# A change to a kernel

A Trainium2 kernel in Tile. Each change is traced through the code before it is run; then its result is given, and at the end why.

## The inputs

From the reference program:

~~~python
D_MODEL = 1024
BATCH = 1
SEQ = 1024
DEPTH = 1
MEM_LEN = 256
N_MLSTM_HEADS = 4
MLSTM_HEAD_DIM = 128
MLSTM_WIDTH = N_MLSTM_HEADS * MLSTM_HEAD_DIM
CONV_WIDTH = 4
MLSTM_CHUNK = 128
N_DIFF_HEADS = 4
DIFF_QK_DIM = 64
DIFF_V_DIM = 2 * DIFF_QK_DIM
DIFF_WIDTH = N_DIFF_HEADS * DIFF_V_DIM
Q_BLOCK = 128
N_MEM_HEADS = 4
MEM_HEAD_DIM = 128
MEM_WIDTH = N_MEM_HEADS * MEM_HEAD_DIM
MIX_WIDTH = MLSTM_WIDTH + DIFF_WIDTH + MEM_WIDTH
IN_WIDTHS = (MLSTM_WIDTH, MLSTM_WIDTH, MLSTM_WIDTH,
             2 * N_DIFF_HEADS * DIFF_QK_DIM, 2 * N_DIFF_HEADS * DIFF_QK_DIM, DIFF_WIDTH, DIFF_WIDTH,
             MEM_WIDTH, MEM_WIDTH)
IN_WIDTH = 4608
NORM_EPS = 1e-6
kernel_name = 'hybrid_mlstm_diffattn_memxattn'
_first_inputs = setup_inputs
_narrow_inputs = setup_inputs
~~~

The reference program's inputs, by name, type and shape:

~~~text
x: float32 [1, 1024, 1024]
mem: float32 [1, 256, 1024]
norm_g: float32 [1, 1024]
w_in: float32 [1, 1024, 4608]
conv_w: float32 [1, 4, 512]
conv_b: float32 [1, 512]
wq_m: float32 [1, 4, 128, 128]
wk_m: float32 [1, 4, 128, 128]
wv_m: float32 [1, 4, 128, 128]
w_if: float32 [1, 1536, 8]
b_if: float32 [1, 8]
mnorm_g: float32 [1, 512]
skip_m: float32 [1, 512]
lam_q1: float32 [1, 64]
lam_k1: float32 [1, 64]
lam_q2: float32 [1, 64]
lam_k2: float32 [1, 64]
dnorm_g: float32 [1, 512]
mem_norm_g: float32 [1, 1024]
w_mem_kv: float32 [1, 1024, 1024]
w_out: float32 [1, 1536, 1024]
final_g: float32 [1024]
~~~

## The kernel

This version passes the check below. Parts that the changes do not touch are left out, as marked.

~~~python
from contextlib import ExitStack
import concourse.bass as bass
import concourse.tile as tile
from concourse import mybir
from concourse.masks import make_identity
from concourse._compat import with_exitstack
F32 = mybir.dt.float32
F32R = mybir.dt.float32r
BF16 = mybir.dt.bfloat16
AF = mybir.ActivationFunctionType
ALU = mybir.AluOpType
AX = mybir.AxisListType
P = 128
S = 1024
D = 1024
NB = 8
H = 4
EPS = 1e-6
NEG = -1.0e30
LAM_INIT = 0.2
CS = float(P) ** -0.5
POOL_LO = ("wkm0", "wkm1")
BUFS = {"h": 16, "w": 8, "g": 5, "qk": 14, "vd": 4, "p": 4, "pT": 2}
WIDE = ("qk",)
C_XM, C_OM, C_ZM, C_QD, C_KD, C_VD, C_ZD, C_QC, C_ZC = [512 * i for i in range(9)]
@with_exitstack
def hybrid_layer(ctx: ExitStack, tc: tile.TileContext, x, mem, norm_g, w_in, conv_w, conv_b, wq_m, wk_m,
                 wv_m, w_if, b_if, mnorm_g, skip_m, lam_q1, lam_k1, lam_q2, lam_k2, dnorm_g, mem_norm_g,
                 w_mem_kv, w_out, final_g, out):
    nc = tc.nc
    act, dve, pool, pe = nc.scalar, nc.vector, nc.gpsimd, nc.tensor
    load = nc.sync.dma_start
    store = nc.sync.dma_start
    x, mem, w_in, w_mem_kv, w_out, out = x[0], mem[0], w_in[0], w_mem_kv[0], w_out[0], out[0]
    cst = ctx.enter_context(tc.tile_pool(name="cst", bufs=1))
    sm = ctx.enter_context(tc.tile_pool(name="sm", bufs=3))
    ps = ctx.enter_context(tc.tile_pool(name="ps", bufs=2, space=bass.MemoryType.PSUM))
    dr = ctx.enter_context(tc.tile_pool(name="dr", bufs=1, space=bass.MemoryType.DRAM))
    big = ctx.enter_context(tc.tile_pool(name="big", bufs=1))
    def slot(tag, name, dt=F32, n=1024):
        tile_ = big.tile([P, max(n, 1032) if tag in WIDE else n], dt, tag=tag, bufs=BUFS[tag], name=name)
        return tile_[:, :n] if tag in WIDE else tile_
    def half(name):
        return slot("g", name, n=512)
    def pj(name):
        return ps.tile([P, 512], F32, tag="pj", name=name)
    def po(name):
        return ps.tile([P, 512], F32, tag="o", name=name)
    def pbig(name):
        return ps.tile([P, 1024], F32, tag="s", name=name)
    act.preload_act_table_set("natural_log_exp_and_others")
    ident = cst.tile([P, P], F32, name="ident")
    make_identity(nc, ident)
    identb = cst.tile([P, P], BF16, name="identb")
    dve.tensor_copy(out=identb, in_=ident)
    maskb = cst.tile([P, P], BF16, name="maskb")
    dve.memset(maskb, 0.0)
    pool.affine_select(out=maskb, in_=maskb, pattern=[[-1, P]], compare_op=ALU.is_ge, fill=NEG, base=0,
                       channel_multiplier=1)
    mhalf = cst.tile([P, 8], F32, name="mhalf")
    dve.memset(mhalf, -0.5)
    def rsqrt_mean(dst, ssq, n, width, tag):
        t = sm.tile([P, 8], F32, tag="rs", name=f"rs_{tag}")
        dve.tensor_scalar(out=t[:, :width], in0=ssq, scalar1=1.0 / n, scalar2=EPS, op0=ALU.mult, op1=ALU.add)
        pool.tensor_tensor(out=dst, in0=t[:, :width], in1=mhalf[:, :width], op=ALU.pow)
    def split(dst_hi, dst_lo, src):
        act.activation(dst_hi, src, AF.Copy)
        dve.tensor_tensor(out=dst_lo, in0=src, in1=dst_hi.bitcast(F32), op=ALU.subtract)
    def split_w(hi, lo, raw, lo_eng=None):
        pool.tensor_scalar(out=hi, in0=raw, scalar1=1.0, scalar2=0.0, op0=ALU.mult, op1=ALU.add)
        (lo_eng or dve).tensor_tensor(out=lo, in0=raw, in1=hi.bitcast(F32), op=ALU.subtract)
    def sigmoid(dst, src, tmp):
        act.activation(tmp, src, AF.Exp, scale=-1.0)
        act.activation(tmp, tmp, AF.Ln, bias=1.0)
        act.activation(dst, tmp, AF.Exp, scale=-1.0)
    stream, raws = [], {}
    def plan_w(src, c0, tag, wide=False, wtag="w", rtag="w"):
        v = src.rearrange("(k p) c -> p k c", p=P)
        for g in range(2 if wide else 1):
            ap = v[:, 4 * g:4 * g + 4, c0:c0 + 256] if wide else v[:, :, c0:c0 + P]
            stream.append((f"{tag}{g}" if wide else tag, ap, 4 if wide else 8, wtag, rtag))
    for h in range(H):
        plan_w(w_mem_kv, h * P, f"wkm{h}")
    for cg in range(2):
        plan_w(w_mem_kv, 512 + 256 * cg, f"wvm{cg}", True, "qk")
    for h in range(H):
        plan_w(w_in, C_QC + h * P, f"wqc{h}")
        plan_w(w_in, C_ZC + h * P, f"wzc{h}")
    for h in range(H):
        plan_w(w_in, C_XM + h * P, f"wxm{h}")
    for cg in range(2):
        plan_w(w_in, C_OM + 256 * cg, f"wom{cg}", True)
    for h in range(H):
        plan_w(w_in, C_ZM + h * P, f"wzm{h}")
    for cg in range(2):
        plan_w(w_in, C_VD + 256 * cg, f"wvd{cg}", True)
    for n_, h in (("q", 0), ("k", 0), ("q", 1), ("k", 1), ("z", 0), ("q", 2), ("k", 2), ("z", 1), ("q", 3), ("k", 3), ("z", 2),
                  ("z", 3)):
        plan_w(w_in, {"q": C_QD, "k": C_KD, "z": C_ZD}[n_] + h * P, f"w{n_}d{h}")
    def fetch_w(n):
        while len(raws) < min(n, len(stream)):
            tag, ap, kk, _, rtag = stream[len(raws)]
            raw = raws[tag] = slot(rtag, f"{tag}r")
            load(out=raw.rearrange("p (k c) -> p k c", k=kk), in_=ap)
    def load_w(tag):
        i = [e[0] for e in stream].index(tag)
        fetch_w(i + 1 + {"wzc0": 1, "wqc1": 1, "wzc1": 0}.get(tag, 2))
        kk, wtag = stream[i][2:4]
        hi, lo = [slot(wtag, f"{tag}{part}", F32R) for part in range(2)]
        split_w(hi, lo, raws[tag], pool if tag in POOL_LO else None)
        return [v.rearrange("p (k c) -> p k c", k=kk) for v in (hi, lo)]
    def load_w256(tag):
        return [load_w(f"{tag}{g}") for g in range(2)]
    def hT_ap(t, k, part, c0, n):
        return hT[t, k // 2, part][:, k % 2, c0:c0 + n]
    def proj_T_steps(w, t, tag):
        acc = pj(tag)
        n = 0
        for k in range(8):
            for wp, hp in ((0, 0), (0, 1), (1, 0)):
                pe.matmul(acc, lhsT=w[wp][:, k, :], rhs=hT_ap(t, k, hp, 0, 512), start=n == 0, stop=n == 23)
                n += 1
                yield
        return acc
    def run(steps):
        while True:
            try:
                next(steps)
            except StopIteration as e:
                return e.value
    def proj_T(w, t, tag):
        return run(proj_T_steps(w, t, tag))
    def proj_N(w2, b, tag):
        acc = pj(tag)[:, :256]
        n = 0
        for k in range(8):
            for hp, wp in ((0, 0), (0, 1), (1, 0)):
                pe.matmul(acc, lhsT=hT_ap(b // 4, k, hp, (b % 4) * P, P), rhs=w2[k // 4][wp][:, k % 4, :],
                          start=n == 0, stop=n == 23)
                n += 1
        return acc
    Y = dr.tile([NB, P, 12, P], F32, name="Yd")
    def store_y(kt, t, ap):
        store(out=Y[4 * t:4 * t + 4, :, kt, :].rearrange("b p s -> p b s"),
              in_=ap.rearrange("p (b s) -> p b s", b=4))
    def norm_transpose(src, blocks, g_, tag, sink):
        gbc, gsrc = g_
        for b in blocks:
            xt = slot("p", f"{tag}x{b}")
            load(out=xt, in_=src[b * P:(b + 1) * P, :])
            if b == 0 and gsrc is not None:
                load(out=gbc, in_=gsrc[0].partition_broadcast(P))
            xn = slot("pT", f"{tag}n{b}")
            ssq = sm.tile([P, 1], F32, tag="ssq", name=f"{tag}ssq{b}")
            act.activation(xn, xt, AF.Square, accum_out=ssq)
            rstd = sm.tile([P, 1], F32, tag="rstd", name=f"{tag}rstd{b}")
            rsqrt_mean(rstd, ssq, D, 1, f"{tag}{b}")
            dve.scalar_tensor_tensor(out=xn, in0=xt, scalar=rstd, in1=gbc, op0=ALU.mult, op1=ALU.mult)
            pt = pbig(f"{tag}pt{b}")
            for k in range(8):
                pe.transpose(out=pt[:, k * P:(k + 1) * P], in_=xn[:, k * P:(k + 1) * P], identity=ident)
            for k0, kk, dhi, dlo in sink(b):
                split(dhi, dlo, pt[:, k0 * P:(k0 + kk) * P].rearrange("p (k t) -> p k t", k=kk))
    mT = [[slot("vd", f"mT{g}{part}", F32R).rearrange("p (k m) -> p k m", k=4) for part in range(2)]
          for g in range(2)]
    hT = {}
    for t in range(2):
        for kp in range(4):
            for part in range(2):
                hT[t, kp, part] = slot("h", f"hT{t}{kp}{part}", F32R).rearrange("p (k t) -> p k t", k=2)
    def m_sink(b):
        return [[4 * g, 4] + [mT[g][part][:, :, b * P:(b + 1) * P] for part in range(2)] for g in range(2)]
    def x_sink(b):
        c = slice((b % 4) * P, (b % 4 + 1) * P)
        return [[2 * kp, 2] + [hT[b // 4, kp, part][:, :, c] for part in range(2)] for kp in range(4)]
    mgbc = slot("qk", "mgbc")
    gbc = slot("qk", "gbc")
    norm_transpose(mem, range(2), (mgbc, mem_norm_g), "m", m_sink)
    kmh = slot("qk", "kmh", F32R).rearrange("p (h m) -> p h m", h=H)
    kml = slot("qk", "kml", F32R).rearrange("p (h m) -> p h m", h=H)
    vm = slot("qk", "vm").rearrange("p (b c) -> p b c", b=2)
    def km_head(h):
        w = load_w(f"wkm{h}")
        acc = pj(f"km{h}")[:, :256]
        n = 0
        for k in range(8):
            for wp, mp_ in ((0, 0), (0, 1), (1, 0)):
                pe.matmul(acc, lhsT=w[wp][:, k, :], rhs=mT[k // 4][mp_][:, k % 4, :], start=n == 0, stop=n == 23)
                n += 1
        split(kmh[:, h, :], kml[:, h, :], acc)
    def vm_cols(cg):
        w2 = load_w256(f"wvm{cg}")
        for b in range(2):
            acc = pj(f"vm{cg}{b}")[:, :256]
            n = 0
            for k in range(8):
                for mp_, wp in ((0, 0), (0, 1), (1, 0)):
                    pe.matmul(acc, lhsT=mT[k // 4][mp_][:, k % 4, b * P:(b + 1) * P],
                              rhs=w2[k // 4][wp][:, k % 4, :], start=n == 0, stop=n == 23)
                    n += 1
            act.activation(vm[:, b, cg * 256:(cg + 1) * 256], acc, AF.Copy)
    wcomb = cst.tile([P, 64], F32, name="wcomb")
    wqk = []
    def gate_weights():
        wif = half("wif")[:, :96].rearrange("p (g c) -> p g c", g=12)
        load(out=wif, in_=w_if[0].rearrange("(g p) c -> p g c", p=P))
        wsrc, wt = slot("p", "wsrc"), slot("pT", "wt")
        pc = po("wcp")
        both = slot("qk", "wqk", F32R)
        wqk.extend(both[:, i * 512:i * 512 + 512].rearrange("p (h e) -> p h e", h=H) for i in range(2))
        for g, src in enumerate((wq_m, wk_m, wv_m)):
            half_ = slice((g % 2) * 512, (g % 2) * 512 + 512)
            raw, wT = wsrc[:, half_], wt[:, half_]
            load(out=raw.rearrange("p (h e) -> p h e", h=H), in_=src[0].rearrange("h d e -> d h e"))
            pt = po(f"wtp{g}")
            for h in range(H):
                pe.transpose(out=pt[:, h * P:(h + 1) * P], in_=raw[:, h * P:(h + 1) * P], identity=ident)
            act.activation(wT, pt, AF.Copy)
            if g == 1:
                for h in range(H):
                    for i in range(2):
                        pe.matmul(pc[:, h * 8:h * 8 + 8], lhsT=wt[:, i * 512 + h * P:i * 512 + (h + 1) * P],
                                  rhs=wif[:, 4 * i + h, :], start=i == 0, stop=i == 1)
                pq = po("wqkp")
                for h in range(H):
                    pe.matmul(pq[:, h * P:(h + 1) * P], lhsT=wt[:, h * P:(h + 1) * P],
                              rhs=wt[:, 512 + h * P:512 + (h + 1) * P], start=True, stop=True)
                act.activation(raw, pq, AF.Copy, scale=CS)
                split(both[:, :512], both[:, 512:], raw)
        for h in range(H):
            pe.matmul(pc[:, 32 + h * 8:40 + h * 8], lhsT=wt[:, h * P:(h + 1) * P], rhs=wif[:, 8 + h, :], start=True,
                      stop=True)
        dve.tensor_copy(out=wcomb, in_=pc[:, :64])
    qc, szc = {}, {}
    wc_ = {}
    def cross_weights(h):
        qc[h] = slot("qk", f"qch{h}", F32R), slot("qk", f"qcl{h}", F32R)
        szc[h] = slot("qk", f"szc{h}", n=1032)[:, :1024]
        wc_[h] = load_w(f"wqc{h}"), load_w(f"wzc{h}")
    def cross_proj(h, t):
        (qh, ql), sz = qc[h], szc[h]
        c = slice(t * 512, t * 512 + 512)
        split(qh[:, c], ql[:, c], proj_T(wc_[h][0], t, f"qc{h}{t}"))
        acc = proj_T(wc_[h][1], t, f"zc{h}{t}")
        sigmoid(sz[:, c], acc, sz[:, c])
        dve.tensor_tensor(out=sz[:, c], in0=acc, in1=sz[:, c], op=ALU.mult)
    def cross_core(h, t):
        (qh, ql), sz = qc[h], szc[h]
        sc = pbig(f"sc{h}{t}").rearrange("p (b m) -> p b m", b=4)
        for b in range(4):
            tok = slice((4 * t + b) * P, (4 * t + b + 1) * P)
            for n, (a_, b_) in enumerate(((qh, kmh), (qh, kml), (ql, kmh))):
                pe.matmul(sc[:, b, :], lhsT=a_[:, tok], rhs=b_[:, h, :], start=n == 0, stop=n == 2)
        nb = sm.tile([P, 4], F32, tag="cnb", name=f"cnb{h}{t}")
        dve.tensor_reduce(out=nb, in_=sc, op=ALU.max, axis=AX.X)
        dve.tensor_scalar(out=nb, in0=nb, scalar1=-CS, scalar2=None, op0=ALU.mult)
        pr = slot("p", f"cp{h}{t}").rearrange("p (b m) -> p b m", b=4)
        sums = sm.tile([P, 4], F32, tag="csum", name=f"csum{h}{t}")
        for b in range(4):
            act.activation(pr[:, b, :], sc[:, b, :], AF.Exp, scale=CS, bias=nb[:, b:b + 1],
                           accum_out=sums[:, b:b + 1])
        dve.reciprocal(out=sums, in_=sums)
        for b in range(4):
            pool.tensor_scalar(out=pr[:, b, :], in0=pr[:, b, :], scalar1=sums[:, b:b + 1], scalar2=0.0,
                               op0=ALU.mult, op1=ALU.add)
        pT = [slot(t_, f"cpT{t_}{h}{t}", F32R).rearrange("p (m s) -> p m s", m=2) for t_ in ("p", "pT")]
        for m in range(2):
            pt = po(f"cpt{h}{t}{m}")
            for b in range(4):
                pe.transpose(out=pt[:, b * P:(b + 1) * P], in_=pr[:, b, m * P:(m + 1) * P], identity=ident)
            split(pT[0][:, m, :], pT[1][:, m, :], pt)
        acc = po(f"oc{h}{t}")
        for m in range(2):
            for n, (a_, b_) in enumerate(((vmh, 0), (vml, 0), (vmh, 1))):
                pe.matmul(acc, lhsT=a_[:, m, h * P:(h + 1) * P], rhs=pT[b_][:, m, :], start=m == 0 and n == 0,
                          stop=m == 1 and n == 2)
        c = slice(t * 512, t * 512 + 512)
        dve.tensor_tensor(out=sz[:, c], in0=acc, in1=sz[:, c], op=ALU.mult)
        store_y(4 + h, t, sz[:, c])
    def x_block(b):
        norm_transpose(x, (b,), (gbc, norm_g if b == 0 else None), "x", x_sink)
    km_head(0)
    km_head(1)
    x_block(0)
    km_head(2)
    x_block(1)
    km_head(3)
    x_block(2)
    vm_cols(0)
    x_block(3)
    vm_cols(1)
    cross_weights(0)
    x_block(4)
    cross_proj(0, 0)
    x_block(5)
    cross_weights(1)
    x_block(6)
    cross_proj(1, 0)
    x_block(7)
    vmh = slot("qk", "vmh", F32R).rearrange("p (b c) -> p b c", b=2)
    vml = slot("qk", "vml", F32R).rearrange("p (b c) -> p b c", b=2)
    split_w(vmh, vml, vm, pool)
    mn = cst.tile([P, H], F32, name="mn")
    sk = cst.tile([P, H], F32, name="sk")
    cb = cst.tile([P, H], F32, name="cb")
    cw = cst.tile([P, 4, H], F32, name="cw")
    bif = cst.tile([P, 8], F32, name="bif")
    load(out=mn, in_=mnorm_g[0].rearrange("(h p) -> p h", p=P))
    load(out=sk, in_=skip_m[0].rearrange("(h p) -> p h", p=P))
    load(out=cb, in_=conv_b[0].rearrange("(h p) -> p h", p=P))
    for k in range(4):
        load(out=cw[:, k, :], in_=conv_w[0][k].rearrange("(h p) -> p h", p=P))
    load(out=bif, in_=b_if[0].partition_broadcast(P))
    dnc = cst.tile([P, H], F32, name="dnc")
    load(out=dnc, in_=dnorm_g[0].rearrange("(h p) -> p h", p=P))
    dve.tensor_scalar(out=dnc, in0=dnc, scalar1=1.0 - LAM_INIT, scalar2=None, op0=ALU.mult)
    lamt = slot("p", "lamt")
    lamv = lamt[:, :256].rearrange("p (i e) -> p i e", i=4)
    for i, v in enumerate((lam_q1, lam_k1, lam_q2, lam_k2)):
        load(out=lamv[:, i, :], in_=v[0].partition_broadcast(P))
    nlam = cst.tile([P, 1], F32, name="nlam")
    lt = lamt[:, 256:384].rearrange("p (i e) -> p i e", i=2)
    ls = cst.tile([P, 2], F32, name="ls")
    for i in range(2):
        dve.tensor_tensor(out=lt[:, i, :], in0=lamv[:, 2 * i, :], in1=lamv[:, 2 * i + 1, :], op=ALU.mult)
    dve.tensor_reduce(out=ls, in_=lt, op=ALU.add, axis=AX.X)
    act.activation(ls, ls, AF.Exp)
    dve.tensor_tensor(out=nlam, in0=ls[:, 1:2], in1=ls[:, 0:1], op=ALU.subtract)
    dve.tensor_scalar(out=nlam, in0=nlam, scalar1=LAM_INIT, scalar2=None, op0=ALU.subtract)
    gate_weights()
    cross_proj(0, 1)
    cross_proj(1, 1)
    for h in range(H):
        if h > 1:
            cross_weights(h)
            for t in range(2):
                cross_proj(h, t)
        for t in range(2):
            cross_core(h, t)
    lo64, hi64 = slice(0, 64), slice(64, 128)
    QA, KA, KB, od_, ssq_, zg = {}, {}, {}, {}, {}, {}
    wd_ = {}
    def diff_w(tag):
        if tag not in wd_:
            wd_[tag] = load_w(tag)
        return wd_[tag]
    DW = ["wqd0", "wkd0", "wqd1", "wkd1", "wzd0", "wqd2", "wkd2", "wzd1", "wqd3", "wkd3", "wzd2", "wzd3"]
    def diff_w2(tag):
        w = diff_w(tag)
        i = DW.index(tag) + 1
        if i < len(DW):
            diff_w(DW[i])
        return w
    def proj_steps(h):
        w = diff_w2(f"wqd{h}")
        q = QA[h] = [slot("qk", f"QA{h}{m}", F32R) for m in range(2)]
        for t in range(2):
            c = slice(t * 512, t * 512 + 512)
            acc = yield from proj_T_steps(w, t, f"qd{h}{t}")
            for m, src, oth in ((0, lo64, hi64), (1, hi64, lo64)):
                act.activation(q[m][src, c], acc[src], AF.Copy, scale=0.125)
                dve.scalar_tensor_tensor(out=q[m][oth, c], in0=acc[src], scalar=0.125, in1=q[m][src, c].bitcast(F32),
                                         op0=ALU.mult, op1=ALU.subtract)
        w = diff_w2(f"wkd{h}")
        ka = KA[h] = [slot("qk", f"KA{h}{m}", F32R) for m in range(2)]
        kb = KB[h] = [slot("qk", f"KB{h}{m}", F32R) for m in range(2)]
        for t in range(2):
            c = slice(t * 512, t * 512 + 512)
            acc = yield from proj_T_steps(w, t, f"kd{h}{t}")
            for m, src, oth in ((0, lo64, hi64), (1, hi64, lo64)):
                for dst in (src, oth):
                    act.activation(ka[m][dst, c], acc[src], AF.Copy)
                for dst in (src, oth):
                    dve.tensor_tensor(out=kb[m][dst, c], in0=acc[src], in1=ka[m][src, c].bitcast(F32),
                                      op=ALU.subtract)
    def z_steps(h):
        w = diff_w2(f"wzd{h}")
        for t in (1, 0):
            acc = yield from proj_T_steps(w, t, f"zd{h}{t}")
            sg = zg[h, t] = half(f"szd{h}{t}")
            sigmoid(sg, acc, sg)
            dve.scalar_tensor_tensor(out=sg, in0=acc, scalar=dnc[:, h:h + 1], in1=sg, op0=ALU.mult, op1=ALU.mult)
    bk = {}
    def scores(h, j, m):
        if h not in od_:
            od_[h] = slot("qk", f"od{h}", n=1032)[:, :1024].rearrange("p (b c) -> p b c", b=NB)
            ssq_[h] = sm.tile([P, NB], F32, tag="dssq", name=f"dssq{h}")
        n = (j + 1) * P
        if m == 0:
            bk[h, j] = [sm.tile([P, 2], F32, tag=tg, name=f"{tg}{h}{j}") for tg in ("dnb", "dsum")] + [[]]
        nb, sums, pp = bk[h, j][:3]
        sc = pbig(f"ds{h}{j}{m}")
        lhs = QA[h][m][:, j * P:(j + 1) * P]
        for c0 in range(0, n, 512):
            w_ = min(512, n - c0)
            last = c0 + w_ == n
            pe.matmul(sc[:, c0:c0 + w_], lhsT=lhs, rhs=KA[h][m][:, c0:c0 + w_], start=True, stop=False)
            pe.matmul(sc[:, c0:c0 + w_], lhsT=lhs, rhs=KB[h][m][:, c0:c0 + w_], start=False, stop=not last)
            if last:
                pe.matmul(sc[:, n - P:n], lhsT=identb, rhs=maskb, start=False, stop=True)
        dve.tensor_reduce(out=nb[:, m:m + 1], in_=sc[:, :n], op=ALU.max, axis=AX.X, negate=True)
        p_ = slot("p", f"dp{h}{j}{m}")
        act.activation(p_[:, :n], sc[:, :n], AF.Exp, bias=nb[:, m:m + 1], accum_out=sums[:, m:m + 1])
        pp.append(p_)
        if m:
            rec = sm.tile([P, 3], F32, tag="drec", name=f"drec{h}{j}")
            bk[h, j].append(rec)
            dve.reciprocal(out=rec[:, :2], in_=sums)
            dve.scalar_tensor_tensor(out=rec[:, 2:3], in0=rec[:, 1:2], scalar=nlam, in1=sums[:, 0:1], op0=ALU.mult,
# ... lines 410 to 412 left out
    def turn(h, j):
        pp = bk[h, j][2]
        pT = slot("pT", f"dpT{h}{j}")
        bk[h, j].append(pT)
        for g in range(0, j + 1, 4):
            cnt = min(4, j + 1 - g)
            pt = po(f"dpt{h}{j}{g}")
            for i in range(cnt):
                pe.transpose(out=pt[:, i * P:(i + 1) * P], in_=pp[0][:, (g + i) * P:(g + i + 1) * P], identity=ident)
            if g:
                dve.tensor_copy(out=pT[:, g * P:(g + cnt) * P], in_=pt[:, :cnt * P])
            else:
                act.activation(pT[:, g * P:(g + cnt) * P], pt[:, :cnt * P], AF.Copy)
    def values(h, j):
        rec, pT = bk[h, j][3:]
        od, ssq = od_[h], ssq_[h]
        acc = po(f"dov{h}{j}")[:, :P]
        for i in range(j + 1):
            pe.matmul(acc, lhsT=pT[:, i * P:(i + 1) * P], rhs=vd[h][:, i, :], start=i == 0, stop=i == j)
        dve.tensor_scalar(out=od[:, j, :], in0=acc, scalar1=rec[:, 0:1], scalar2=None, op0=ALU.mult)
        sq = sm.tile([P, P], F32, tag="dsq", name=f"dsq{h}{j}", bufs=2)
        act.activation(sq, acc, AF.Square, scale=rec[:, 0:1], accum_out=ssq[:, j:j + 1])
    def diff_norm(h, ts):
        od = od_[h]
        b0, b1 = 4 * ts[0], 4 * ts[-1] + 4
        rstd = sm.tile([P, NB], F32, tag="drstd", name=f"drstd{h}{b0}")
        rsqrt_mean(rstd[:, b0:b1], ssq_[h][:, b0:b1], P, b1 - b0, f"d{h}{b0}")
        for j in range(b0, b1):
            pool.tensor_scalar(out=od[:, j, :], in0=od[:, j, :], scalar1=rstd[:, j:j + 1], scalar2=0.0,
                               op0=ALU.mult, op1=ALU.add)
    def diff_out(h, ts):
        for t in ts:
            sg = zg[h, t]
            pt = po(f"dot{h}{t}")
            for i in range(4):
                pe.transpose(out=pt[:, i * P:(i + 1) * P], in_=od_[h][:, 4 * t + i, :], identity=ident)
            dve.tensor_tensor(out=sg, in0=pt, in1=sg, op=ALU.mult)
            store_y(8 + h, t, sg)
    def vd_block(cg, b, w2):
        acc = proj_N(w2, b, f"vd{cg}{b}")
        act.activation(vd[2 * cg][:, b, :], acc[:, :P], AF.Copy)
        dve.tensor_copy(out=vd[2 * cg + 1][:, b, :], in_=acc[:, P:])
    SOd = [dr.tile([P, 512], F32, name=f"SOd{b}") for b in range(NB)]
    def om_cols(cg):
        w2 = load_w256(f"wom{cg}")
        for b in range(NB):
            acc = proj_N(w2, b, f"om{cg}{b}")
            so = half(f"so{cg}{b}")[:, :256]
            sigmoid(so, acc, so)
            store(out=SOd[b][:, cg * 256:(cg + 1) * 256], in_=so)
    xm, xcv = [], []
    for h in range(H):
        xm.append(slot("qk" if h < 3 else "vd", f"xm{h}"))
        xcv.append(slot("qk" if h < 3 else "vd", f"xcv{h}"))
    wkm, wvm = slot("qk", "wkm"), slot("qk", "wvm")
    wkc = wkm[:, :544].rearrange("p (h e) -> p h e", h=H)
    wvc = wvm[:, :544].rearrange("p (h e) -> p h e", h=H)
    SG = half("SG").rearrange("p (b k c) -> p b k c", b=NB, k=8)
    def mlstm_weights():
        pool.tensor_scalar(out=wkc[:, :, :P], in0=ident.unsqueeze(1).broadcast_to([P, H, P]), scalar1=1.0, scalar2=0.0,
                           op0=ALU.mult, op1=ALU.add)
        load(out=wvc[:, :, :P], in_=wv_m[0].rearrange("h d e -> d h e"))
        for i, dst in enumerate((wkc, wvc)):
            pool.tensor_scalar(out=dst[:, :, P:], in0=wcomb[:, 32 * i:32 * i + 32].rearrange("p (h c) -> p h c", h=H),
                               scalar1=1.0, scalar2=0.0, op0=ALU.mult, op1=ALU.add)
    QKd = dr.tile([NB, P, 2, H, P], F32, name="QKd")
    KVd = dr.tile([NB, P, 1032], F32, name="KVd")
    SZd = [dr.tile([4, P, 512], F32, name=f"SZd{t}") for t in range(2)]
    def xm_proj(h):
        w = load_w(f"wxm{h}")
        for t in range(2):
            act.activation(xm[h][:, t * 512:(t + 1) * 512], proj_T(w, t, f"xm{h}{t}"), AF.Copy)
        xc = xcv[h]
        act.activation(xc, xm[h], AF.Identity, scale=cw[:, 3, h:h + 1], bias=cb[:, h:h + 1])
        for k in range(3):
            d = 3 - k
            dve.scalar_tensor_tensor(out=xc[:, d:], in0=xm[h][:, :S - d], scalar=cw[:, k, h:h + 1], in1=xc[:, d:],
                                     op0=ALU.mult, op1=ALU.add)
        sg = slot("p", f"xsg{h}")
        sigmoid(sg, xc, sg)
        dve.tensor_tensor(out=xc, in0=xc, in1=sg, op=ALU.mult)
    def qk_head(h):
        xh, xl = slot("qk", f"xh{h}", F32R), slot("qk", f"xl{h}", F32R)
        split(xh, xl, xcv[h])
        store(out=QKd[:, :, 1, h, :].rearrange("b p s -> p b s"), in_=xcv[h].rearrange("p (b s) -> p b s", b=NB))
        tmp = slot("qk", f"qkt{h}")
        for t in range(2):
            c = slice(t * 512, t * 512 + 512)
            acc = po(f"qk{h}{t}")
            for n, (a_, b_) in enumerate(((0, xh), (0, xl), (1, xh))):
                pe.matmul(acc, lhsT=wqk[a_][:, h, :], rhs=b_[:, c], start=n == 0, stop=n == 2)
            act.activation(tmp[:, c], acc, AF.Copy)
        store(out=QKd[:, :, 0, h, :].rearrange("b p s -> p b s"), in_=tmp.rearrange("p (b s) -> p b s", b=NB))
    def kv_block(b):
# ... lines 507 to 510 left out
        sgv = SG[:, b].rearrange("p (s g h) c -> p s g h c", s=2, g=2)
        pk = [po(f"ka{b}{g}")[:, :272].rearrange("p (h c) -> p h c", h=2) for g in range(2)]
        pv = pbig(f"vb{b}")
        for h in range(H):
            pe.matmul(pk[h // 2][:, h % 2, :], lhsT=xcv[h][:, tok], rhs=wkc[:, h, :], start=True, stop=True)
        for h in range(H):
            o = (h // 2) * 512 + (h % 2) * 136
            pe.matmul(pv[:, o:o + 136], lhsT=xm[h][:, tok], rhs=wvc[:, h, :], start=True, stop=True)
        vb = pv.rearrange("p (g r) -> p g r", g=2)[:, :, :272].rearrange("p g (h c) -> p g h c", h=2)
        for g in range(2):
            act.activation(kv[:, g * 256:(g + 1) * 256].rearrange("p (h c) -> p h c", h=2), pk[g][:, :, :P], AF.Copy)
            dve.tensor_copy(out=sgv[:, 0, g], in_=pk[g][:, :, P:])
        dve.tensor_copy(out=v4, in_=vb[:, :, :, :P])
        dve.tensor_copy(out=sgv[:, 1], in_=vb[:, :, :, P:])
        store(out=KVd[b], in_=kv)
    RBd = dr.tile([NB, 2, H, P], F32, name="RBd")
    DCd = dr.tile([H, NB], F32, name="DCd")
    dec = cst.tile([P, H, NB], F32, name="dec")
    colA = cst.tile([P, NB, H], F32, name="colA")
    colW = cst.tile([P, NB, H], F32, name="colW")
    colE = cst.tile([P, NB, H], F32, name="colE")
    def gates():
        G = cst.tile([P, NB, 8], F32, name="G")
        dve.tensor_reduce(out=G, in_=SG.rearrange("p b k c -> p b c k"), op=ALU.add, axis=AX.X)
        dve.tensor_tensor(out=G, in0=G, in1=bif.unsqueeze(1).broadcast_to([P, NB, 8]), op=ALU.add)
        LF = cst.tile([P, NB, H], F32, name="LF")
        L2 = cst.tile([P, NB, H], F32, name="L2")
        act.activation(L2, G[:, :, 4:], AF.Abs)
        act.activation(L2, L2, AF.Exp, scale=-1.0)
        act.activation(L2, L2, AF.Ln, bias=1.0)
        dve.tensor_scalar(out=LF, in0=G[:, :, 4:], scalar1=0.0, scalar2=None, op0=ALU.min)
        dve.tensor_tensor(out=LF, in0=LF, in1=L2, op=ALU.subtract)
        pf, pi = pbig("pf"), pbig("pi")
        for b in range(NB):
            pe.transpose(out=pf[0:H, b * P:(b + 1) * P], in_=LF[:, b, :], identity=ident)
        for b in range(NB):
            pe.transpose(out=pi[0:H, b * P:(b + 1) * P], in_=G[:, b, 0:H], identity=ident)
        rb, rA = slot("vd", "rb"), slot("vd", "rA")
        rM, rd = slot("p", "rM"), slot("p", "rd")
        rneg, rint = slot("p", "rneg"), slot("p", "rint")
        cs_ = slot("pT", "cs")
        rows = lambda a: a[0:H]
        chk = lambda a: a[0:H].rearrange("p (b s) -> p b s", b=NB)
# ... lines 554 to 558 left out
        dve.tensor_tensor(out=rows(rA), in0=pi[0:H], in1=rows(rb), op=ALU.subtract)
        act.activation(chk(rneg)[:, 1:, 0], chk(rb)[:, :NB - 1, P - 1], AF.Copy)
        dve.tensor_tensor_scan(out=rows(rM), data0=rows(rneg), data1=rows(rA), initial=0.0, op0=ALU.add, op1=ALU.max)
        mp = cst.tile([H, NB], F32, name="mp")
        pool.memset(mp, 0.0)
        dve.tensor_tensor(out=mp[:, 1:], in0=chk(rb)[:, :NB - 1, P - 1], in1=chk(rM)[:, :NB - 1, P - 1], op=ALU.add)
        dve.tensor_tensor(out=chk(rint), in0=mp.unsqueeze(2).broadcast_to([H, NB, P]), in1=chk(rM), op=ALU.subtract)
        act.activation(rows(rint), rows(rint), AF.Exp)
        act.activation(rows(rd), rows(rM), AF.Copy, scale=-1.0)
        for g, row in enumerate((rd, rint)):
            store(out=RBd[:, g].rearrange("b h s -> h b s"), in_=chk(row))
        decr = cst.tile([H, NB], F32, name="decr")
        dve.tensor_copy(out=decr, in_=chk(rint)[:, :, P - 1])
        store(out=DCd, in_=decr)
        load(out=dec, in_=DCd.partition_broadcast(P))
        act.activation(cs_[0:H], rows(rA), AF.Copy)
        dve.tensor_tensor(out=cs_[32:32 + H].rearrange("p (b s) -> p b s", b=NB), in0=chk(rA),
                          in1=chk(rM)[:, :, P - 1:P].broadcast_to([H, NB, P]), op=ALU.subtract)
        dve.tensor_tensor(out=cs_[64:64 + H], in0=rows(rb), in1=rows(rM), op=ALU.add)
        pcol = pbig("pcol")
        for b in range(NB):
            pe.transpose(out=pcol[:, b * P:b * P + 96], in_=cs_[0:96, b * P:(b + 1) * P], identity=ident[0:96, 0:96])
        pcv = pcol.rearrange("p (b s) -> p b s", b=NB)
        dve.tensor_copy(out=colA, in_=pcv[:, :, 0:H])
# ... lines 583 to 595 left out
    def zm_head(h):
        w = load_w(f"wzm{h}")
        for t in range(2):
            acc = proj_T(w, t, f"zm{h}{t}")
            sg = half(f"szm{h}{t}")
            sigmoid(sg, acc, sg)
            dve.tensor_tensor(out=sg, in0=acc, in1=sg, op=ALU.mult)
            store(out=SZd[t][:, :, h * P:(h + 1) * P].rearrange("b p s -> p b s"),
                  in_=sg.rearrange("p (b s) -> p b s", b=4))
    hs = lambda a, h, o=0, n=P, st=P: a[:, o + h * st:o + h * st + n]
    ymr_ = {}
    ct_ = {-1: None}
    uu, cl_, so_ = {}, {}, {}
    def chunk_load(c):
        kv = slot("qk", f"kvc{c}", n=1032)
        load(out=kv, in_=KVd[c])
        t1 = slot("qk", f"t1{c}")
        load(out=t1, in_=QKd[c].rearrange("p g h s -> p (g h s)"))
        rbc = slot("qk", f"rbc{c}")
        load(out=rbc, in_=RBd[c].rearrange("g h s -> (g h s)").partition_broadcast(P))
        cl_[c] = kv, t1, rbc
    def out_load(c):
        soz = so_[c] = slot("qk", f"soz{c}")
        load(out=soz[:, :512], in_=SOd[c])
        load(out=soz[:, 512:], in_=SZd[c // 4][c % 4])
    wv_ = {}
    def chunk_a(c):
        kv, t1, rbc = cl_[c]
        wv_[c] = slot("qk", f"wc{c}", n=1032)
        pS = po(f"pS{c}")
        for h in range(H):
            pe.matmul(hs(pS, h), lhsT=hs(t1, h, 512), rhs=hs(t1, h), start=True, stop=True)
        for h in range(H):
            dve.tensor_scalar(out=hs(rbc, h), in0=hs(rbc, h), scalar1=colA[:, c, h:h + 1], scalar2=None, op0=ALU.add)
        pool.affine_select(out=rbc[:, :512].rearrange("p (h s) -> p h s", h=H),
                           in_=rbc[:, :512].rearrange("p (h s) -> p h s", h=H), pattern=[[0, H], [1, P]],
# ... lines 632 to 636 left out
        for h in range(H):
            pool.tensor_scalar(out=wav[:, h, :], in0=hs(kv, h, 512, 129, 130), scalar1=colW[:, c, h:h + 1],
                               scalar2=0.0, op0=ALU.mult, op1=ALU.add)
            pool.tensor_scalar(out=hs(t1, h, 512), in0=hs(t1, h, 512), scalar1=sk[:, h:h + 1], scalar2=0.0, op0=ALU.mult,
                               op1=ALU.add)
    def chunk_b(c):
# ... lines 643 to 664 left out
        r = sm.tile([P, 2, 2], F32, tag="mr", name=f"mr{c}")
# ... lines 666 to 673 left out
    def chunk_out(c):
# ... lines 675 to 678 left out
        mv = sm.tile([P, H, 2], F32, tag="mv", name=f"mv{c}")
        st = sm.tile([P, H, 6], F32, tag="bst", name=f"bst{c}")
# ... lines 681 to 684 left out
        rst = sm.tile([P, H], F32, tag="mrs", name=f"mrs{c}")
# ... lines 686 to 690 left out
        pt = po(f"mt{c}")
# ... lines 692 to 699 left out
    KORD = (4, 5, 0, 1, 2, 3)
    CORD = (4, 5, 6, 7, 0, 1, 2, 3)
    WO = [(kp, nh) for kp in KORD for nh in range(2)]
    def fetch_wo(n):
        wov = w_out.rearrange("(k p) c -> p k c", p=P)
        while len(wor_) < min(n, len(WO)):
            kp, nh = WO[len(wor_)]
            raw = wor_[kp, nh] = slot("vd" if len(wor_) % 5 < 3 else "qk", f"wor{kp}{nh}")
            load(out=raw.rearrange("p (k c) -> p k c", k=2),
                 in_=wov[:, 2 * kp:2 * kp + 2, nh * 512:(nh + 1) * 512])
    def split_wo(kps):
        for kp in kps:
            for nh in range(2):
                i = WO.index((kp, nh))
                fetch_wo(i + 5)
                hi, lo = wo[kp, nh] = [slot("w" if kp > 3 else "h", f"wo{kp}{nh}{part}", F32R) for part in range(2)]
                raw = wor_[kp, nh]
                if i < 6 and i % 2 == 0:
                    pool.tensor_scalar(out=hi, in0=raw, scalar1=1.0, scalar2=0.0, op0=ALU.mult, op1=ALU.add)
                else:
                    act.activation(hi, raw, AF.Copy)
                (pool if i < 6 else dve).tensor_tensor(out=lo, in0=raw, in1=hi.bitcast(F32), op=ALU.subtract)
    yp_, yd_, xr_, accs_ = {}, {}, {}, {}
    def y_load(c, rtag="p"):
        yr = slot(rtag, f"yr{c}")
        load(out=yr, in_=Y[c, :, 0:8, :].rearrange("p k s -> p (k s)"))
        yh, yl = yp_[c] = slot("qk", f"yh{c}", F32R), slot("qk", f"yl{c}", F32R)
        split(yh, yl, yr)
    def yd_load(c):
        yr = slot("p", f"ydr{c}")[:, :512]
        load(out=yr, in_=Y[c, :, 8:12, :].rearrange("p k s -> p (k s)"))
        yd = yd_[c] = slot("pT", f"yd{c}", F32R)
        split(yd[:, :512], yd[:, 512:], yr)
        xr = xr_[c] = slot("qk", f"xr{c}")
        load(out=xr, in_=x[c * P:(c + 1) * P, :])
    def product_steps(c, nh, kps, c0=0, n_=512, acc=None):
        if c == CORD[1] and (c, 0) not in accs_:
            two = pbig(f"op{c}")
# ... lines 738 to 741 left out
        for kp in kps:
# ... lines 743 to 752 left out
    def products(*a):
        run(product_steps(*a))
    def out_block(c, kps=KORD):
        xr = xr_[c]
        fs = sm.tile([P, 2], F32, tag="fssq", name=f"fssq{c}")
        fr = sm.tile([P, 1], F32, tag="rstd", name=f"frstd{c}")
        if c == CORD[-1]:
            xg = slot("qk", f"xg{c}")
            fs3 = sm.tile([P, 4], F32, tag="fssq3", name="fssq3", bufs=1)
# ... lines 762 to 811 left out
    ctx.enter_context(tc.manual_schedule(engines={mybir.EngineType.PE}))
    MM = 0.232
# ... lines 814 to 816 left out
    def fill(n):
        while n > 0 and todo:
            try:
                next(todo[0])
                n -= 1
            except StopIteration:
                todo.pop(0)
        return n
    def step(blk, n):
# ... lines 826 to 838 left out
        pend["V"], pend["T"] = pend["T"], blk
    def stage(blocks, n_mm, after=None):
        span = n_mm * MM + sum(block_us(j) for _, j in blocks)
        done, used = 0.0, 0
        for i, (h, j) in enumerate(blocks):
            want = max(0, round(((i + 1) * span / len(blocks) - done - block_us(j)) / MM))
            want = min(want, n_mm - used)
            step((h, j), want)
            used += want
            done += want * MM + block_us(j)
            if after:
                after(i)
    def tail(h):
        def f(i):
            if i == 1 and h:
                diff_norm(h - 1, (0, 1))
            if i == 3 and h:
                diff_out(h - 1, (0, 1))
        return f
    JS = (0, 7, 1, 6, 2, 5, 3, 4)
# ... lines 859 to 890 left out
    load(out=fg, in_=final_g.partition_broadcast(P))
# ... lines 892 to 898 left out
_INS = ['x', 'mem', 'norm_g', 'w_in', 'conv_w', 'conv_b', 'wq_m', 'wk_m', 'wv_m', 'w_if', 'b_if', 'mnorm_g', 'skip_m',
        'lam_q1', 'lam_k1', 'lam_q2', 'lam_k2', 'dnorm_g', 'mem_norm_g', 'w_mem_kv', 'w_out', 'final_g']
_OUTS = [((1, 1024, 1024), 'float32')]
def kernel(**inputs):
# ... lines 903 to 909 left out
    for name in _INS:
        a = _np.ascontiguousarray(inputs[name])
        arrays[f"in_{name}_dram"] = a
        args.append(nc.dram_tensor(f"in_{name}_dram", a.shape, _mybir.dt.from_np(a.dtype), kind="ExternalInput").ap())
    for i, (shape, dtype) in enumerate(_OUTS):
        dt = _mybir.dt.from_np(_np.dtype(dtype))
        args.append(nc.dram_tensor(f"out_{i}_dram", shape, dt, kind="ExternalOutput").ap())
# ... lines 917 to 922 left out
~~~

## The check

Each version is built for the chip and then run in the instruction-level simulator with its race detector on. The run must end, and the outputs must be finite and agree with the reference within bounds. A version can fail by a data race, a semaphore race, a deadlock, NaN or inf, wrong values, a read of memory that it has not written, or a refusal by the build. The simulator fills memory that was never written with NaN and refuses most reads of bytes that still belong to an earlier tile. Tile gives a tile its slot at its first write; tiles of one tag take their slots in the order in which the code first writes them, while other ready work may be reordered; a deadlock over slots is found when the kernel is built.

## Change 1, to the kernel above

~~~diff
--- before.py
+++ after.py
@@ -80,9 +80,9 @@
             ap = v[:, 4 * g:4 * g + 4, c0:c0 + 256] if wide else v[:, :, c0:c0 + P]
             stream.append((f"{tag}{g}" if wide else tag, ap, 4 if wide else 8, wtag, rtag))
     for h in range(H):
-        plan_w(w_mem_kv, h * P, f"wkm{h}")
+        plan_w(w_mem_kv, h * P, f"wkm{h}", rtag="h")
     for cg in range(2):
-        plan_w(w_mem_kv, 512 + 256 * cg, f"wvm{cg}", True, "qk")
+        plan_w(w_mem_kv, 512 + 256 * cg, f"wvm{cg}", True, "qk", "h")
     for h in range(H):
         plan_w(w_in, C_QC + h * P, f"wqc{h}")
         plan_w(w_in, C_ZC + h * P, f"wzc{h}")
@@ -143,31 +143,29 @@
     def store_y(kt, t, ap):
         store(out=Y[4 * t:4 * t + 4, :, kt, :].rearrange("b p s -> p b s"),
               in_=ap.rearrange("p (b s) -> p b s", b=4))
-    def norm_transpose(src, blocks, g_, tag, sink):
-        gbc, gsrc = g_
-        for b in blocks:
-            xt = slot("p", f"{tag}x{b}")
-            load(out=xt, in_=src[b * P:(b + 1) * P, :])
-            if b == 0 and gsrc is not None:
-                load(out=gbc, in_=gsrc[0].partition_broadcast(P))
-            xn = slot("pT", f"{tag}n{b}")
-            ssq = sm.tile([P, 1], F32, tag="ssq", name=f"{tag}ssq{b}")
-            act.activation(xn, xt, AF.Square, accum_out=ssq)
-            rstd = sm.tile([P, 1], F32, tag="rstd", name=f"{tag}rstd{b}")
-            rsqrt_mean(rstd, ssq, D, 1, f"{tag}{b}")
-            dve.scalar_tensor_tensor(out=xn, in0=xt, scalar=rstd, in1=gbc, op0=ALU.mult, op1=ALU.mult)
-            pt = pbig(f"{tag}pt{b}")
-            for k in range(8):
-                pe.transpose(out=pt[:, k * P:(k + 1) * P], in_=xn[:, k * P:(k + 1) * P], identity=ident)
-            for k0, kk, dhi, dlo in sink(b):
-                split(dhi, dlo, pt[:, k0 * P:(k0 + kk) * P].rearrange("p (k t) -> p k t", k=kk))
+    def norm_load(src, b, tag):
+        xt = slot("p", f"{tag}x{b}")
+        load(out=xt, in_=src[b * P:(b + 1) * P, :])
+        return xt
+    def norm_mul(xt, b, gbc, tag):
+        xn = slot("pT", f"{tag}n{b}")
+        ssq = sm.tile([P, 1], F32, tag="ssq", name=f"{tag}ssq{b}")
+        act.activation(xn, xt, AF.Square, accum_out=ssq)
+        rstd = sm.tile([P, 1], F32, tag="rstd", name=f"{tag}rstd{b}")
+        rsqrt_mean(rstd, ssq, D, 1, f"{tag}{b}")
+        dve.scalar_tensor_tensor(out=xn, in0=xt, scalar=rstd, in1=gbc, op0=ALU.mult, op1=ALU.mult)
+        return xn
+    def norm_turn(xn, b, tag, sink, pt=None):
+        pt = pbig(f"{tag}pt{b}") if pt is None else pt
+        for k in range(8):
+            pe.transpose(out=pt[:, k * P:(k + 1) * P], in_=xn[:, k * P:(k + 1) * P], identity=ident)
+        for k0, kk, dhi, dlo in sink(b):
+            split(dhi, dlo, pt[:, k0 * P:(k0 + kk) * P].rearrange("p (k t) -> p k t", k=kk))
+    def busy(pt, n):
+        for _ in range(n):
+            pe.matmul(pt[:, :512], lhsT=identb, rhs=identb.unsqueeze(1).broadcast_to([P, 4, P]), start=True, stop=True)
     mT = [[slot("vd", f"mT{g}{part}", F32R).rearrange("p (k m) -> p k m", k=4) for part in range(2)]
           for g in range(2)]
-    hT = {}
-    for t in range(2):
-        for kp in range(4):
-            for part in range(2):
-                hT[t, kp, part] = slot("h", f"hT{t}{kp}{part}", F32R).rearrange("p (k t) -> p k t", k=2)
     def m_sink(b):
         return [[4 * g, 4] + [mT[g][part][:, :, b * P:(b + 1) * P] for part in range(2)] for g in range(2)]
     def x_sink(b):
@@ -175,7 +173,28 @@
         return [[2 * kp, 2] + [hT[b // 4, kp, part][:, :, c] for part in range(2)] for kp in range(4)]
     mgbc = slot("qk", "mgbc")
     gbc = slot("qk", "gbc")
-    norm_transpose(mem, range(2), (mgbc, mem_norm_g), "m", m_sink)
+    xt_ = {}
+    order = ExitStack()
+    order.enter_context(tc.manual_schedule(engines={mybir.EngineType.PE}))
+    mx = [norm_load(mem, 0, "m")]
+    load(out=mgbc, in_=mem_norm_g[0].partition_broadcast(P))
+    mx.append(norm_load(mem, 1, "m"))
+    grow, ones = slot("h", "grow")[0:1], half("ones")[0:1, :P]
+    nc.scalar.dma_start(out=grow, in_=norm_g)
+    dve.memset(ones, 1.0)
+    fetch_w(2)
+    xt_[0] = norm_load(x, 0, "x")
+    fetch_w(4)
+    xt_[1] = norm_load(x, 1, "x")
+    fetch_w(8)
+    mp_ = pbig("mpt0")
+    busy(mp_, 16)
+    norm_turn(norm_mul(mx[0], 0, mgbc, "m"), 0, "m", m_sink, mp_)
+    gp = [pj(f"gp{i}") for i in range(2)]
+    for i in range(2):
+        pe.matmul(gp[i], lhsT=ones, rhs=grow[:, i * 512:(i + 1) * 512], start=True, stop=True)
+        act.activation(gbc[:, i * 512:(i + 1) * 512], gp[i], AF.Copy)
+    norm_turn(norm_mul(mx[1], 1, mgbc, "m"), 1, "m", m_sink)
     kmh = slot("qk", "kmh", F32R).rearrange("p (h m) -> p h m", h=H)
     kml = slot("qk", "kml", F32R).rearrange("p (h m) -> p h m", h=H)
     vm = slot("qk", "vm").rearrange("p (b c) -> p b c", b=2)
@@ -277,8 +296,16 @@
         c = slice(t * 512, t * 512 + 512)
         dve.tensor_tensor(out=sz[:, c], in0=acc, in1=sz[:, c], op=ALU.mult)
         store_y(4 + h, t, sz[:, c])
+    hT = {}
+    def hT_slots(t):
+        for kp in range(4):
+            for part in range(2):
+                hT[t, kp, part] = slot("h", f"hT{t}{kp}{part}", F32R).rearrange("p (k t) -> p k t", k=2)
+    hT_slots(0)
     def x_block(b):
-        norm_transpose(x, (b,), (gbc, norm_g if b == 0 else None), "x", x_sink)
+        if b not in xt_:
+            xt_[b] = norm_load(x, b, "x")
+        norm_turn(norm_mul(xt_[b], b, gbc, "x"), b, "x", x_sink)
     km_head(0)
     km_head(1)
     x_block(0)
@@ -289,6 +316,7 @@
     vm_cols(0)
     x_block(3)
     vm_cols(1)
+    hT_slots(1)
     cross_weights(0)
     x_block(4)
     cross_proj(0, 0)
@@ -297,22 +325,20 @@
     x_block(6)
     cross_proj(1, 0)
     x_block(7)
+    order.close()
     vmh = slot("qk", "vmh", F32R).rearrange("p (b c) -> p b c", b=2)
     vml = slot("qk", "vml", F32R).rearrange("p (b c) -> p b c", b=2)
     split_w(vmh, vml, vm, pool)
-    mn = cst.tile([P, H], F32, name="mn")
-    sk = cst.tile([P, H], F32, name="sk")
-    cb = cst.tile([P, H], F32, name="cb")
-    cw = cst.tile([P, 4, H], F32, name="cw")
+    vrow = half("vrow")[0:32, :P]
+    for i, v in enumerate((mnorm_g[0], skip_m[0], conv_b[0], *(conv_w[0][k] for k in range(4)), dnorm_g[0])):
+        load(out=vrow[4 * i:4 * i + 4, :], in_=v.rearrange("(h p) -> h p", p=P))
+    pv_ = po("vcols")
+    pe.transpose(out=pv_[:, :32], in_=vrow, identity=ident[0:32, 0:32])
+    vcol = cst.tile([P, 8, H], F32, name="vcol")
+    dve.tensor_copy(out=vcol, in_=pv_[:, :32].rearrange("p (i h) -> p i h", i=8))
+    mn, sk, cb, cw, dnc = vcol[:, 0], vcol[:, 1], vcol[:, 2], vcol[:, 3:7], vcol[:, 7]
     bif = cst.tile([P, 8], F32, name="bif")
-    load(out=mn, in_=mnorm_g[0].rearrange("(h p) -> p h", p=P))
-    load(out=sk, in_=skip_m[0].rearrange("(h p) -> p h", p=P))
-    load(out=cb, in_=conv_b[0].rearrange("(h p) -> p h", p=P))
-    for k in range(4):
-        load(out=cw[:, k, :], in_=conv_w[0][k].rearrange("(h p) -> p h", p=P))
     load(out=bif, in_=b_if[0].partition_broadcast(P))
-    dnc = cst.tile([P, H], F32, name="dnc")
-    load(out=dnc, in_=dnorm_g[0].rearrange("(h p) -> p h", p=P))
     dve.tensor_scalar(out=dnc, in0=dnc, scalar1=1.0 - LAM_INIT, scalar2=None, op0=ALU.mult)
     lamt = slot("p", "lamt")
     lamv = lamt[:, :256].rearrange("p (i e) -> p i e", i=4)
~~~

### Trace

**Step 1. The diff, hunk by hunk.**
- Plan: the four `wkm` raws and the four `wvm` raws (`wvm00` to `wvm11`) move from tag `w` to tag `h`. The split halves stay in `w` (wkm) and `qk` (wvm).
- `norm_transpose` becomes `norm_load`, `norm_mul` and `norm_turn`. `busy` is new. The early `hT` tiles are removed.
- Prologue: `manual_schedule(engines={PE})` is opened as `order`. Loads are issued early, `grow` (tag `h`) and `ones` (tag `g`) are new, 16 `busy` matmuls go into `mpt0`, and `gbc` is now built by two matmuls in `gp0`/`gp1` (tag `pj`).
- `hT_slots(0)` comes before `x_block`, and `hT_slots(1)` after `vm_cols(1)`.
- `order.close()` follows `x_block(7)`. Eight small vectors go through `vrow` (tag `g`), a transpose into `vcols` (tag `o`), and `vcol` (cst).

**Step 2. Tag `h`, 16 slots.** First writes in code order are `grow`, then `wkm0r` to `wkm3r` and `wvm00r` to `wvm11r` (`fetch_w(8)` covers exactly stream indices 0 to 7). That is 9 tiles. `hT_slots(0)` adds 8, making 17. The 17th needs one release, and `grow` ends with the `gp` matmuls, before `x_block(0)` on PE. `hT_slots(1)` needs 8 more, first written in `x_block(4)`; by then all eight raws have been split for `km_head` and `vm_cols`. Live at that point are 8 + 8 = 16, so this tag fits.

**Step 3. The `gbc` path.** `grow` is `[1, 1024]` and is filled by `nc.scalar.dma_start(out=grow, in_=norm_g)`; `ones` is memset. The matmul has K=1, M=128, N=512, which is one bank. Each of the 128 rows receives g, and `act.activation(gbc[...], gp[i], AF.Copy)` writes both halves before `norm_mul` of any x block reads `gbc`. Names and bytes agree.

**Step 4. `busy`.** It reads `identb`, written earlier, and writes bank 0 of `mpt0`. The transposes then overwrite the same tile on the same engine, and the Trainium skill says matmuls complete in program order. No one reads the busy values. The rhs is `[P, 4, P]` with a zero step against a 2-D output of 512 columns: element counts match, but the printed lines do not show whether the builder compares ranks.

**Step 5. `vrow`.** i runs 0 to 7 and rows 4i to 4i+3 are loaded, so all 32 rows are written. The transpose gives `pv_[p, 4i+h]`, and `vcol[:, i, h]` follows. Index 0 is mnorm, 1 skip, 2 conv_b, 3 to 6 conv taps, 7 dnorm. These match the names `mn, sk, cb, cw, dnc`, and `cw[:, k, h:h+1]` still indexes properly.

**Step 6. What does in-order PE do to slot waits?** Inside `order`, PE follows code order. Tag `p`: `mx0`, `mx1`, `xt0` and `xt1` fill 4 slots, and `xt2` waits only for `mx0`, which is read earlier. Tag `qk`: `mgbc`, `gbc`, `kmh`, `kml`, four wvm halves, `vm` and four more make 13. `qch0`, `qcl0` and `szc0` need 2 releases, from `mgbc` and the first wvm halves, both finished earlier. Neither blocks.

**Step 7. Tag `w`, 8 slots, under that order.** The wkm halves take 8 tiles, all finished after `km_head(3)`. Then:
- `load_w("wvm10")`: i=6, `fetch_w(9)` writes `wqc0r`. `load_w("wvm11")`: `fetch_w(10)` writes `wzc0r`.
- `cross_weights(0)`: `wqc0` has i=8, `fetch_w(11)` writes `wqc1r`, then `wqc0` hi and lo. `wzc0`, i=9 with offset 1, fetches nothing more; its hi and lo are written. `wqc0r` and `wzc0r` are then free. Live: `wqc1r` plus four halves, 5.
- `cross_weights(1)`: `wqc1`, i=10 with offset 1, `fetch_w(12)` writes `wzc1r`, then `wqc1` hi and lo: 8 live, and `wqc1r` frees after its split, leaving 7.
- `wzc1`, offset 0: hi takes the 8th slot. lo is a 9th tile.

Which of the eight can free before `wzc1` lo is written? `wzc1r` is read by lo's own subtract, `in0=raw, in1=hi.bitcast(F32)`. `wzc1` hi is also its input. `wqc1` hi and lo are needed by `cross_proj(1, 1)`. `wqc0` and `wzc0` hi and lo are needed by `cross_proj(0, 1)`. Both of those calls come after `order.close()`. So lo waits for a PE read in `cross_proj(0, 1)`.

**Step 8. Can PE reach `cross_proj(0, 1)`?** `cross_proj(1, 0)` stands before `x_block(7)`. Its second projection runs `for wp, hp in ((0, 0), (0, 1), (1, 0))`, so the third matmul of k=0 reads `wzc1` lo. In code order PE halts there, and the transposes of `x_block(7)` come after it. `cross_proj(0, 1)` uses `hT_ap(1, k, hp, 0, 512)`, all 512 tokens, including block 7's columns, written from those transposes. Even if instructions after `order.close()` could be taken ahead of the blocked chain, their data would be missing.

The cycle: `wzc1` lo waits for a slot of `wqc0`; `wqc0` waits for `qc01`; `qc01` waits for block 7; block 7's transposes wait behind `zc10`; `zc10` waits for `wzc1` lo.

**Step 9. The same count must be reconciled with the code before the change.** There the same nine tiles met eight slots, but PE was not ordered here. `zc10` could start on hi in one `pj` slot and stall, while block 7's transposes (tag `s`) and `qc01` (the other `pj` slot, after `qc10` is evacuated) went ahead. `qc01` finishing frees `wqc0`, and lo is written. That reordering was the escape, and the new `order` removes it.

**Step 10. Weighing.** The `h` tag, `gbc` and `vcol` close. The rank of the `busy` operand is an open builder question with small weight. The slot cycle in `w` follows on every schedule that keeps PE in code order up to `x_block(7)`, so the forecast is a deadlock reported by the build.

Verdict before the run: it deadlocks (chance of passing: 8 in 100).

### Result

The version deadlocked.

~~~text
DeadlockException: Deadlock detected!
Tile wzc11_691 (needed by I-693, InstTensorTensor from kernel.py::71) is waiting for a slot of tag 'w' of pool 'big' (bufs=8); all of that tag's slots are held by wqc00_563, wqc01_564, wqc10_686, wqc11_687, wzc00_567, wzc01_568, wzc10_690, wzc1r_684.
If the tiles on a line above must be live at the same time, raise bufs= for their tag or give some of them another tag.
  line 943, in kernel: with _tile.TileContext(nc, schedule_with_timeline_sim=True) as tc:
~~~

## Trying a fix

Step 7 found this. `wzc11` is `wzc1` lo, its writer is the subtract in `split_w`, and the message's eight holders are step 7's eight, `wzc1r` included. A repair must supply one slot; reading `wzc1r` into tag `p` does, and keeps `order`.

~~~diff
--- before.py
+++ after.py
@@ -86,5 +86,5 @@
     for h in range(H):
         plan_w(w_in, C_QC + h * P, f"wqc{h}")
-        plan_w(w_in, C_ZC + h * P, f"wzc{h}")
+        plan_w(w_in, C_ZC + h * P, f"wzc{h}", rtag="p" if h == 1 else "w")
     for h in range(H):
         plan_w(w_in, C_XM + h * P, f"wxm{h}")
~~~

In `w`, the halves of `wqc0`, `wzc0`, `wqc1` and `wzc1` then make exactly 8, and the three raws before them end with their splits. In `p`, `wzc1r` comes between the tiles of x blocks 5 and 6; it waits only for an earlier block and frees after its split. Tile sizes match and no space is added. Building got as far as scheduling, so the operand of `busy` was accepted; races or values hidden until now remain the risk. Chance of passing: 83 in 100.

The patched version passed the check.

The run confirms the forecast: with `wzc1r` in tag `p`, the build and the simulated check pass; the patched version was not run on a chip. The patch cures the fault for the check and keeps all of change 1. It gives up some freedom in `p`: the loads of blocks 6 and 7 may each have to wait for one more release in that tag. Closing `order` before `cross_proj(1, 0)`, which supplies no slot, is another possible repair, untried, at the price of part of the imposed order. So the statement before the run that a repair must supply one slot was too strict.

## Why change 1 failed

The rule: a tile can wait for a slot only if the uses that must end before some slot of its tag is freed can still run. `order` puts block 7's transposes, whose results the readers that would free one need, behind the instruction that needs the waiting tile. The message gives the slot list; the engine side of the cycle comes from the code. Before the change TensorE was free there, so those readers could go first (that order was not shown).

On a chip. The build stops while the instructions are being ordered, so no program exists and nothing reaches a chip.

The trace in hindsight. The forecast of a deadlock was right. Steps 7 and 8 decided it, and both hold: step 7 gave the slot list, and step 8 the TensorE part, which the message does not print. Step 9's account of how the earlier kernel escaped is reasoning from the code, not run. The doubt left open in step 4, the rank of the `busy` operand, is settled for the build and simulator by the patched version, which keeps those lines.

To carry over. When a change holds an engine to code order, recount each tag's live tiles at every first write there, and check that the last use freeing the needed slot does not stand, directly or through its inputs, behind an instruction waiting for that slot or for the tile that is to take it.
